# A change to a kernel

A Trainium2 kernel in raw Bass. Each change is traced through the code before it is run; then its result is given, and at the end why.

## The inputs

From the reference program:

~~~python
D_MODEL = 2048
BATCH = 1
SEQ = 256
DEPTH = 2
CHUNK = 64
N_MIXERS = 2
N_A = (DEPTH + 1) // 2
N_B = DEPTH // 2
RMS_EPS = 1e-6
A_HEAD = 64
A_HEADS = D_MODEL // A_HEAD
A_DECAY_LORA = max(32, int(round(1.8 * D_MODEL ** 0.5 / 32)) * 32)
A_AAA_LORA = max(32, int(round(1.8 * D_MODEL ** 0.5 / 32)) * 32)
A_MV_LORA = max(32, int(round(1.3 * D_MODEL ** 0.5 / 32)) * 32)
A_GATE_LORA = max(32, int(round(0.6 * D_MODEL ** 0.8 / 32)) * 32)
A_GN_EPS = A_HEAD * 1e-5
B_HEADS = 16
B_HEAD_DIM = 128
B_KV_RANK = 512
B_IDX_HEADS = 8
B_IDX_DIM = 128
TOPK_MAX = 256
Q_BLOCK = 128
B_Q_W = B_HEADS * B_HEAD_DIM
B_QI_W = B_IDX_HEADS * B_IDX_DIM
B_IN_W = B_Q_W + B_KV_RANK + B_QI_W + B_IDX_DIM + B_IDX_HEADS
B_SCALE = B_HEAD_DIM ** -0.5
B_IDX_W_SCALE = (B_IDX_HEADS ** -0.5) * (B_IDX_DIM ** -0.5)
D_FF = ((8 * D_MODEL // 3 + 255) // 256) * 256
kernel_name = 'hybrid_rwkv7_dsa_adaln_encoder'
~~~

## The kernel

This version passes the check below. Parts that the changes do not touch are left out, as marked.

~~~python
from contextlib import ExitStack
import concourse.bass as bass
from concourse import mybir
P = 128
T = 256
D = 2048
KT = D // P
FF = 5632
FT = FF // P
HD = 64
C = 64
NC = T // C
# ... lines 13 to 38 left out
PROLOGUE_ONLY = ("c_loaded", "rows_loaded", "x_loaded", "set", "ident", "blk", "mask_step", "masks", "sig_c", "silu_c", "x_even",
# ... lines 40 to 264 left out
class Program:
# ... lines 266 to 285 left out
    def s(self, name):
        if name not in self.sems:
            self.sems[name] = self.nc.alloc_semaphore(name)
        return self.sems[name]
    def arm(self, eng, names):
        for name in names:
            eng.sem_inc(self.s(name), 1)
    def layout(self):
# ... lines 294 to 319 left out
        self.ident, self.ones, self.blk = square("ident"), square("ones"), square("blk")
# ... lines 321 to 356 left out
        self.R = []
# ... lines 358 to 364 left out
        for j in range(2):
            b = {}
            for n in ("rho_al", "rho_al_now"):
# ... lines 368 to 370 left out
            for n in ("Xd", "Dd", "A1", "A2", "D2", "X2", "W", "E", "F", "B", "Vt", "Kt", "Bt"):
# ... lines 372 to 375 left out
            for n in ("Rr", "Uu", "S"):
# ... lines 377 to 397 left out
        self.ps = self.ctx.enter_context(nc.psum_tensor("ps", [P, 8, 512], F32))
# ... lines 399 to 430 left out
        last = None
# ... lines 432 to 476 left out
    def prologue(self, first):
        nc, s, ps, I = self.nc, self.s, self.ps, self.i
# ... lines 479 to 494 left out
        with nc.Block() as block:
# ... lines 496 to 508 left out
            def _(pool):
                self.arm(pool, LINEAR_ARMED)
                for t, v in ((self.ident, 0.0), (self.ones, 1.0), (self.blk, 0.0)):
# ... lines 512 to 515 left out
                nc.gpsimd.affine_select(out=self.ident[:], in_=self.ident[:], compare_op=ALU.not_equal, fill=1.0, base=0,
                                        pattern=[[-1, P]], channel_multiplier=1).then_inc(s("ident"), 1)
                pool.wait_ge(s("ident"), 1)
# ... lines 519 to 608 left out
            def _(pe):
                pe.wait_ge(s("ident"), 1)
                pe.wait_ge(s("rows_loaded"), 16 * len(rows))
                for n, (t, r, at) in enumerate(tables):
                    last = nc.tensor.transpose(ps[:, 4 + n // 4, (n % 4) * P:(n % 4) * P + r], self.prow[0:r, t, :],
                                               self.ident[0:r, 0:r])
                last.then_inc(s("rows_turned"), 1)
                pe.wait_ge(s("x_loaded"), 16)
                for n in range(8):
                    if n >= 4:
                        pe.wait_ge(s("x_even") if n % 2 == 0 else s("x_odd"), n // 2 - 1)
                    for mm in range(2):
                        for a in range(2):
                            last = nc.tensor.transpose(ps[:, n % 4, (2 * mm + a) * P:(2 * mm + a + 1) * P],
                                                       self.xin[:, a, (2 * n + mm) * P:(2 * n + mm + 1) * P], self.ident[:])
# ... lines 624 to 804 left out
    def loras(self, following):
        nc, s, ps, I = self.nc, self.s, self.ps, self.i
# ... lines 807 to 817 left out
        with nc.Block() as block:
# ... lines 819 to 858 left out
            def _(pe):
                for n, (units, kt, cols, banks, done) in ((0, ((0, 1), 8, 96, (4,), "lora_w")), (2, ((2, 3, 4, 5), 4, 256, (6, 7), "lora_g")),
                                                         (1, ((6, 7), 8, 96, (5,), "lora_a"))):
                    for u in units:
# ... lines 863 to 867 left out
                        for b, bank in enumerate(banks):
                            width = min(cols, P)
                            for kk in range(kt):
                                last = nc.tensor.matmul(ps[0:width, bank, 0:T], w[:, kk, b * P:b * P + width], self.lmix[n][:, k0 + kk, :],
# ... lines 872 to 899 left out
    def rwkv(self):
        nc, s, ps, R = self.nc, self.s, self.ps, self.R
        H = (slice(0, HD), slice(HD, P))
# ... lines 903 to 934 left out
        with nc.Block() as block:
# ... lines 936 to 975 left out
            def _(act):
                def copy(name, dst, src, scale=1.0):
                    nc.scalar.activation(dst, src, ACT.Copy, scale=scale).then_inc(s(name), 1)
                def prep_v(i):
                    for j in range(2):
                        b = R[j]
                        act.wait_ge(s(f"in_loaded{j}"), i * 16 + 16)
                        act.wait_ge(s("bd_zeroed"), 8)
                        past(act, i, "tok_V")
                        for h in range(2):
                            last = nc.scalar.activation(b["vb"][H[h], :, H[h]], chunks(b["in"][H[h], 2, :]), ACT.Copy)
# ... lines 987 to 1005 left out
                def stage_M(i, post):
                    for j in range(2) if post else ():
                        at(act, i - 1, "Yp", j)
                        at(act, i, "ka", j)
                        nc.scalar.activation(chunks(R[j]["q1"][H[0], :]), bank4(j, 0)[H[0], :, H[0]], ACT.Copy).then_inc(s("y0"), 1)
                    for j in range(2):
                        at(act, i, "M1", j)
                        copy("Pi_end", R[j]["Pi_end"][:, 0:NC], chunks(R[j]["Pi"][:])[:, :, C - 1])
                        copy("rho_al_now", R[j]["rho_al_now"][:].rearrange("p c q n -> p (c q n)"),
                             R[j]["rho_al"][:].rearrange("p c q n -> p (c q n)"))
                    for j in range(2):
                        at(act, i, "tokp_V", j)
                        copy("tok_V", R[j]["Vt"][:], bank4(j, 1))
                    for j in range(2) if post else ():
                        ycsq(i - 1, j)
                    for j in range(2):
                        at(act, i, "tokp_K", j)
                        copy("tok_K", R[j]["Kt"][:], bank4(j, 2))
# ... lines 1024 to 1035 left out
                def stage_N(i, prep):
                    for name, bank, dst in (("D2", 0, "D2"), ("X2", 1, "X2"), ("tok_B", 3, "Bt"), ("D4", 2, "Dd"), ("X4", 3, "Xd"),
                                            ("D8", 1, "D2"), ("T16", 3, "X2"), ("T32", 3, "X2")):
                        for j in range(2):
                            at(act, i, "tokp_B" if name == "tok_B" else name + "p", j)
                            copy(name, R[j][dst][:], bank4(j, bank), -1.0 if name == "tok_B" else 1.0)
# ... lines 1042 to 1052 left out
                def stage_C(i):
                    for c in range(NC):
                        for j in range(2):
                            act.wait_ge(s("Rp"), i * 8 + (2 * c + j + 1))
                            copy("R", R[j]["Rr"][:], ps[:, 4 * j + 2, c * P:(c + 1) * P])
                        if c < NC - 1:
                            for j in range(2):
                                act.wait_ge(s("Sp"), i * 6 + (2 * c + j + 1))
                                nc.scalar.activation(R[j]["S"][:], ps[:, 4 * j + 1, c * P:(c + 1) * P], ACT.Copy,
                                                     scale=R[j]["Pi_end"][:, c:c + 1]).then_inc(s("S"), 1)
# ... lines 1063 to 1072 left out
                for j in range(2):
                    at(act, L - 1, "Yp", j)
                    nc.scalar.activation(chunks(R[j]["q1"][H[0], :]), bank4(j, 0)[H[0], :, H[0]], ACT.Copy).then_inc(s("y0"), 1)
# ... lines 1076 to 1079 left out
            def _(dve):
                def tt(name, out, a, b, op):
                    nc.vector.tensor_tensor(out, a, b, op).then_inc(s(name), 1)
                def col(i, first, j):
                    return self.pv[:, bass.ds(i * 2 + (first + j), 1)]
                def prep_a(i):
                    for j in range(2):
# ... lines 1087 to 1089 left out
                        nc.vector.tensor_scalar(b["q1"][:], b["in"][:, 1, :], col(i, PV_KK, j), None, MUL).then_inc(s("q1"), 1)
# ... lines 1091 to 1095 left out
                def prep_b(i, j):
# ... lines 1097 to 1102 left out
                    nc.vector.tensor_scalar(b["k2"][:], a, col(i, PV_KA, j), self.omka[:, bass.ds(i * 2 + j, 1)], MUL, ADD).then_inc(s("t1"), 1)
# ... lines 1104 to 1107 left out
                    nc.vector.scalar_tensor_tensor(b["bon"][:], r, col(i, PV_RK, j), b["k2"][:], MUL, MUL).then_inc(s("rb"), 1)
# ... lines 1109 to 1115 left out
                def prep_d(i, j):
# ... lines 1117 to 1121 left out
                    past(dve, i, "rho_al_now")
                    past(dve, i, "tokp_B")
                    at(dve, i, "Px", j)
                    for name, dst, x_, y_ in (("al", b["rho_al"][:, :, 0], b["kk"], b["Px"]), ("rho", b["rho_al"][:, :, 1], None, b["Pi"])):
# ... lines 1126 to 1131 left out
                def product(name, dst, x_, y_):
                    for h in range(2):
                        last = nc.vector.tensor_tensor(dst[H[h], :, H[h]], chunks(x_[H[h], :]), chunks(y_[H[h], :]), MUL)
                    last.then_inc(s(name), 1)
                def stage_M(i, post):
                    for j in range(2):
# ... lines 1138 to 1140 left out
                        if post:
                            nc.vector.tensor_copy(chunks(b["q1"][H[1], :]), bank4(j, 0)[H[1], :, H[1]]).then_inc(s("y1"), 1)
                        nc.vector.memset(b["S"][:], 0.0).then_inc(s("S0"), 1)
                    for j in range(2):
                        b = R[j]
                        at(dve, i, "M2", j)
                        tt("B", b["B"][:], wide(j, 2, 0), bc(self.m_B), MUL)
                        tt("F", b["F"][:], wide(j, 2, 1), bc(self.m_F), MUL)
                    for j in range(2):
                        b = R[j]
                        at(dve, i, "M1", j)
                        tt("Xd", b["Xd"][:], wide(j, 0, 0), bc(self.m_Xd), MUL)
                        tt("E", b["E"][:], wide(j, 0, 1), bc(self.m_E), MUL)
                    for j in range(2):
                        b = R[j]
                        if post:
                            centred(i - 1, j)
                        at(dve, i, "Xd", j)
                        tt("P1", b["W"][:], bc(self.ident), b["Xd"][:], SUB)
                    for j in range(2):
                        b = R[j]
                        at(dve, i, "M3", j)
                        tt("Dd", b["Dd"][:], bank4(j, 0), bc(self.m_D), MUL)
                        tt("A1", b["A1"][:], bank4(j, 0), bc(self.m_A1), MUL)
                        tt("A2", b["A2"][:], bank4(j, 0), bc(self.m_A2), MUL)
                def centred(i, j):
                    at(dve, i, "meanp", j)
                    nc.vector.scalar_tensor_tensor(R[j]["kk"][:], ps[:, 4 * j + 3, 0:T], -1.0 / HD, R[j]["q1"][:], MUL, ADD).then_inc(s("yc"), 1)
                def gated(i):
                    for j in range(2):
                        b = R[j]
                        at(dve, i, "rsv", j)
                        tt("yn", b["q1"][:], b["kk"][:], b["Px"][:], MUL)
                    for j in range(2):
                        b = R[j]
                        at(dve, i, "yn", j)
                        nc.vector.tensor_scalar(b["q1"][:], b["q1"][:], col(i, PV_LNW, j), col(i, PV_LNB, j), MUL, ADD).then_inc(s("yln"), 1)
                    for j in range(2):
                        b = R[j]
                        at(dve, i, "yln", j)
                        at(dve, i, "bon_now", j)
                        tt("yb", b["q1"][:], b["q1"][:], b["bon_now"][:], ADD)
                    for j in range(2):
                        b = R[j]
                        at(dve, i, "yb", j)
                        dve.wait_ge(s(f"g_loaded{j}"), i * 16 + 16)
                        tt("yg", b["k2"][:], b["q1"][:], b["g"][:], MUL)
                    for j in range(2):
                        at(dve, i, "yg", j)
                        nc.vector.tensor_copy(self.hid_hi[:, bass.ds(i * 2 + j, 1), :], R[j]["k2"][:].unsqueeze(1)).then_inc(s("y_hi"), 1)
                    for j in range(2):
                        at(dve, i, "y_hi", j)
                        m = bass.ds(i * 2 + j, 1)
                        tt("y_lo", self.hid_lo[:, m, :], R[j]["k2"][:].unsqueeze(1), self.hid_hi[:, m, :].bitcast(F32), SUB)
                def stage_N(i, prep):
                    if prep:
                        prep_a(i + 1)
                    ada_half(dve, i, 9)
                    for name, bank, op, prev in (("P2", 0, ADD, "P1"), ("P3", 0, ADD, "P2"), ("P4", 2, ADD, "P3"), ("Z1", 1, None, None),
                                                 ("W32", 0, SUB, "P4"), ("Z2", 1, None, None), ("W64", 0, SUB, "W32")):
                        for j in range(2):
                            b = R[j]
                            at(dve, i, name + "p", j)
                            if op is None:
                                nc.vector.tensor_copy(b["Xd"][:], bank4(j, bank)).then_inc(s(name), 1)
                            else:
                                at(dve, i, prev, j)
                                tt(name, b["W"][:], b["W"][:], bank4(j, bank), op)
                        if prep and name in ("P2", "P3"):
                            prep_b(i + 1, 0 if name == "P2" else 1)
                        if prep and name == "W32":
                            prep_c(i + 1)
                        for n in {"P3": (10,), "P4": (11, 12), "Z1": (13, 14), "W32": (15,)}.get(name, ()):
                            ada_half(dve, i, n)
                    dve.wait_ge(s("ada_summed"), i + (sums0 + 1))
                    nc.vector.tensor_tensor(self.mod[:, bass.ds(i * 8 + 32, 8)], ps[:, 1, 0:8],
                                            self.pv[:, bass.ds(i * 8 + (PV_ADA + 32), 8)], ADD).then_inc(s("mod_ready"), 1)
                def stage_C(i, prep):
                    for c in range(NC):
                        for j in range(2):
                            dve.wait_ge(s("Up"), i * 8 + (2 * c + j + 1))
                            nc.vector.tensor_copy(R[j]["Uu"][:], ps[:, 4 * j + 3, c * P:(c + 1) * P]).then_inc(s("U"), 1)
                        if prep and c < 2:
                            prep_d(i + 1, c)
                            prep_e(i + 1, c)
                        if prep:
                            for n in ((), (), (0, 1, 2), (3, 4))[c]:
                                ada_half(dve, i + 1, n)
                for j in range(2):
                    for n in ("rho_al", "be", "ka", "vb"):
                        nc.vector.memset(R[j][n][:], 0.0).then_inc(s("bd_zeroed"), 1)
                dve.wait_ge(s("bd_zeroed"), 8)
                prep_a(0)
                for j in range(2):
                    prep_b(0, j)
                prep_c(0)
                for j in range(2):
                    prep_d(0, j)
                    prep_e(0, j)
                stage_M(0, False)
                for n in range(9):
                    ada_half(dve, 0, n)
                with dve.Fori(0, L - 1) as i:
                    stage_N(i, True)
                    stage_C(i, True)
                    stage_M(i + 1, True)
                    for n in range(5, 8):
                        ada_half(dve, i + 1, n)
                    gated(i)
                    ada_half(dve, i + 1, 8)
                stage_N(L - 1, False)
                stage_C(L - 1, False)
                for j in range(2):
                    at(dve, L - 1, "Yp", j)
                    nc.vector.tensor_copy(chunks(R[j]["q1"][H[1], :]), bank4(j, 0)[H[1], :, H[1]]).then_inc(s("y1"), 1)
                for j in range(2):
                    centred(L - 1, j)
# ... lines 1258 to 1266 stand in the diff
                        last = nc.tensor.transpose(ps[:, 4 * j + bank, c * P:(c + 1) * P], src[:, c], self.ident[:])
                    last.then_inc(s(name), 1)
                def prep(i):
                    for j in range(2):
                        b = R[j]
                        at(pe, i, "sq", j)
                        nc.tensor.matmul(ps[:, 4 * j + 2, 0:T], self.blk[:], b["kk"][:], start=True, stop=True)
                        at(pe, i, "rb", j)
# ... lines 1275 to 1282 stand in the diff
                def var(i, j):
                    at(pe, i, "ycsq", j)
                    nc.tensor.matmul(ps[:, 4 * j + 3, T:2 * T], self.blk[:], R[j]["rk"][:], start=True, stop=True).then_inc(s("varp"), 1)
                def stage_M(i, post):
                    for j in range(2):
# ... lines 1288 to 1304 stand in the diff
                        turn4("tokp_V", j, 1, R[j]["vb"])
                    for j in range(2):
                        at(pe, i, "F", j)
                        turn4("tokp_K", j, 2, R[j]["ka"])
                    for j in range(2) if post else ():
                        var(i - 1, j)
                steps = (
                    ("D2p", 0, "Xd", "Dd", ("A2",)), ("X2p", 1, "Dd", "Xd", ("tok_V",)), ("tokp_B", 3, "be", None, ()),
                    ("D4p", 2, "X2", "D2", ("D2", "X2", "tok_K")), ("X4p", 3, "D2", "X2", ("tok_B",)),
                    ("P2p", 0, "D2", "W", ("P1",)),
                    ("D8p", 1, "Xd", "Dd", ("D4", "X4")), ("P3p", 0, "Dd", "W", ("P2",)),
                    ("P4p", 2, "D2", "W", ("D8", "P3")),
                    ("T16p", 3, "W", None, ("P4",)), ("Z1p", 1, "A1", "W", ()),
                    ("W32p", 0, "X2", "Xd", ("T16", "Z1")),
                    ("T32p", 3, "W", None, ("W32",)), ("Z2p", 1, "A2", "W", ()),
                    ("W64p", 0, "X2", "Xd", ("T32", "Z2")),
                )
                def stage_N(i, more):
                    for name, bank, lhsT, rhs, needs in steps:
                        for j in range(2):
                            if name == "tokp_B":
                                past(pe, i, "lnv")
                            for n in needs:
                                at(pe, i, n, j)
# ... lines 1329 to 1334 stand in the diff
                    pe.wait_ge(s("ada_added"), i * 8 + 40)
                    for m in range(8):
                        for h in range(2):
                            last = nc.tensor.matmul(ps[:, 1, m:m + 1], self.ada_acc[:, (8 * h + m) * P:(8 * h + m + 1) * P],
                                                    self.ones[:, 0:1], start=h == 0, stop=h == 1)
                    last.then_inc(s("ada_summed"), 1)
                def stage_C(i, more):
                    for c in range(NC):
                        col = slice(c * P, (c + 1) * P)
                        for j in range(2):
                            b = R[j]
                            if c == 0:
                                at(pe, i, "S0", j)
                                at(pe, i, "rho_al_now", j)
                                if more:
# ... lines 1350 to 1380 stand in the diff
                stage_M(0, False)
                with pe.Fori(0, L - 1) as i:
                    stage_N(i, True)
                    stage_C(i, True)
                    stage_M(i + 1, True)
                stage_N(L - 1, False)
                stage_C(L - 1, False)
                for j in range(2):
                    at(pe, L - 1, "y0", j)
                    at(pe, L - 1, "y1", j)
                    mean(L - 1, j)
                for j in range(2):
                    var(L - 1, j)
    def ffn(self, layer, pieces, following):
        I = self.i
        w1, w3 = (I[n][layer].rearrange("(k p) n -> p k n", p=P) for n in ("f_w1", "f_w3"))
        w2 = I["f_w2"][layer]
        runs = ((0, 16), (16, 16), (32, 12))
        phases = []
        for t0, nt in runs:
            def up(i, u, t0=t0):
                q = u % 4
                return (w1 if u < 4 else w3)[:, q * UK:(q + 1) * UK, bass.ds(i * COLS + t0 * P, COLS)], (UK, COLS)
            phases.append((dict(source=up, size=UNIT), nt // 2, UK))
            phases.append((dict(source=self.unit_sources(w2[t0 * P:(t0 + nt) * P], nt // 4), size=nt // 4 * COLS), 4, nt // 4))
        for n, (phase, pairs, kt) in enumerate(phases):
            after = phases[n + 1][0] if n + 1 < len(phases) else following
            if n % 2 == 0:
                prepare = None if n else Normed(self, 6 * layer + 3, 6 * layer + 4)
                self.linear("up", phase, pairs, after, self.act, prepare, Glu(self, pairs), pieces[n])
            else:
                self.linear("down", phase, pairs, after, self.hid, None, AddGated(self, 6 * layer + 5, n == 5),
                            pieces[n], kt)
    def ffn_first(self, layer):
        w1, w3 = (self.i[n][layer].rearrange("(k p) n -> p k n", p=P) for n in ("f_w1", "f_w3"))
        def up(i, u):
            q = u % 4
            return (w1 if u < 4 else w3)[:, q * UK:(q + 1) * UK, bass.ds(i * COLS, COLS)], (UK, COLS)
        return dict(source=up, size=UNIT)
    def index_key(self, following):
        nc, s, ps = self.nc, self.s, self.ps
        s0, p0 = self.split_units, self.pairs
        self.split_units += 8
        self.pairs += 1
        n = 2 * 136
        with nc.Block() as block:
            @block.sync
            def _(sp):
                for u in range(RAW):
                    sp.wait_ge(s("unit_split"), s0 + u + 1)
                    self.load_unit(sp, u, following["source"](0, u))
            @block.scalar
            def _(act):
                for u in range(RAW):
                    self.split_hi(act, 0, u, s0, p0, n)
                act.wait_ge(s("unit_used"), s0 + 8)
                nc.scalar.activation(self.small_beside_proj[:, 0], ps[:, 4:6, T:2 * T], ACT.Copy).then_inc(s("key_small"), 1)
            @block.vector
            def _(dve):
                for u in range(RAW):
                    self.split_lo(dve, 0, u, s0, n)
                dve.wait_ge(s("key_small"), 1)
                nc.vector.tensor_tensor(self.kiw[:], ps[:, 4:6, 0:T], self.small_beside_proj[:, 0], ADD).then_inc(s("kiw"), 1)
            @block.tensor
            def _(pe):
                for u in range(RAW):
                    pe.wait_ge(s("unit_split"), s0 + u + 1)
                    self.multiply(u, 2, 2 * u, KT, 136, ((0, P), (8, 136)), self.act, (4, 5)).then_inc(s("unit_used"), 1)
    def index(self):
        nc, s, ps = self.nc, self.s, self.ps
        width = (P, T)
        jobs = [(qt, h) for h in range(IH) for qt in range(2)]
        barr = (self.barr[:, 0:P], self.barr[:, P:P + T])
        with nc.Block() as block:
            @block.scalar
            def _(act):
                for c in range(5):
                    if c >= 2:
                        act.wait_ge(s("isq_used"), c - 1)
                    src = self.proj[:, 16 + c, :] if c < 4 else self.kiw[:, 0, :]
                    nc.scalar.activation(self.tmp[:, c % 2, :], src, ACT.Square).then_inc(s("isq"), 1)
                for n, (bank, scale, dst) in enumerate(((6, 1.0 / KVR, self.rstd[:]), (7, 1.0 / P, self.tmp[:, 0, :]))):
                    act.wait_ge(s("isq_used"), 5)
                    nc.scalar.activation(dst, ps[:, bank, 0:T], ACT.Ln, scale=scale, bias=self.cst[:, 0:1]).then_inc(s("iln"), 1)
# ... lines 1465 to 1514 left out
            def _(pe):
# ... lines 1516 to 1520 left out
                for qt in range(2):
                    last = nc.tensor.transpose(ps[:, 7, qt * P:(qt + 1) * P], self.kiw[:, 1, qt * P:(qt + 1) * P], self.ident[:])
                last.then_inc(s("wq_turned"), 1)
                for kt in range(2):
                    for c in range(4):
                        pe.wait_ge(s("ckvn"), c + 1)
                        last = nc.tensor.transpose(ps[:, kt, c * P:(c + 1) * P], self.ckvn[:, c, kt * P:(kt + 1) * P], self.ident[:])
# ... lines 1528 to 1534 left out
    def heads(self):
        nc, s, ps, A = self.nc, self.s, self.ps, self.A
        parts = (slice(0, P), slice(P, P + T))
        with nc.Block() as block:
# ... lines 1539 to 1608 left out
            def _(pe):
                with pe.Fori(0, HEADS // 2) as i:
                    def w(name, j):
                        pe.wait_ge(s(name), i * 2 + (j + 1 + one(name)))
                    for j in range(2):
                        pe.wait_ge(s(f"uk_loaded{j}"), i * 16 + 16)
                        pe.wait_ge(s("pT"), i * 2 + 1)
                        for c in range(4):
                            last = nc.tensor.transpose(ps[:, 4 * j, c * P:(c + 1) * P], A[j]["uk"][:, c * P:(c + 1) * P], self.ident[:])
# ... lines 1618 to 1639 left out
                    for j in range(2):
                        w("probs", j)
                        for n, col in enumerate((0, P, 2 * P)):
                            last = nc.tensor.transpose(ps[:, 4 * j, n * P:(n + 1) * P], A[j]["prf"][:, col:col + P], self.ident[:])
# ... lines 1644 to 1651 left out
    def final(self):
        nc, s, ps = self.nc, self.s, self.ps
        n0 = self.norms
        with nc.Block(no_gpsimd_drain=True) as block:
# ... lines 1656 to 1678 left out
            def _(pe):
                self.sum_squares(pe, n0)
                for k in range(KT):
# ... lines 1682 to 1684 left out
                    for a in range(2):
                        last = nc.tensor.transpose(ps[:, k % 4, a * P:(a + 1) * P], self.nt[:, k % 2, a * P:(a + 1) * P], self.ident[:])
# ... lines 1687 to 1776 left out
~~~

## The check

Each version is built for the chip and then run in the instruction-level simulator with its race detector on. The run must end, and the outputs must be finite and agree with the reference within bounds. A version can fail by a data race, a semaphore race, a deadlock, NaN or inf, wrong values, a read of memory that it has not written, or a refusal by the build. The simulator fills memory that was never written with NaN and refuses most reads of bytes that still belong to an earlier tile. The race detector takes semaphore waits and drains, with what follows from them, as order. Queue order serves between TensorE's matmuls and transposes, except in the row-tile case below; on another engine it does not order a compute instruction's write after an earlier compute instruction's read, whatever the distance. It also counts as data races, when nothing orders them, two engines on one PSUM bank and 32-partition quadrant, reads included; two matmuls from different row tiles of one tiling mode into one bank and quadrant; and two Pool instructions in which different Q7 cores both read or both write the same 16 partitions, the cores being counted from each operand's start partition. A wait on an engine's compute instruction covers its earlier compute instructions. Most reads of SBUF or PSUM bytes last written under another tensor's name are refused, padding included.

## Change 1, to the kernel above

~~~diff
--- before.py
+++ after.py
@@ -1258,9 +1258,15 @@
                 gated(L - 1)
             @block.tensor
             def _(pe):
+                def go():
+                    pe.sem_inc(s("go"), 1)
+                def both(o, lhsT, rhs, start=True, stop=True):
+                    for h in H:
+                        last = nc.tensor.matmul(o[h, ..., h], lhsT[h, h], rhs[h, ..., h], start=start, stop=stop, skip_group_check=True)
+                    return last
                 def mm4(name, j, bank, lhsT, rhs):
                     for c in range(NC):
-                        last = nc.tensor.matmul(ps[:, 4 * j + bank, c * P:(c + 1) * P], lhsT[:, c], rhs[:, c], start=True, stop=True)
+                        last = both(ps[:, 4 * j + bank, c * P:(c + 1) * P], lhsT[:, c], rhs[:, c])
                     last.then_inc(s(name), 1)
                 def turn4(name, j, bank, src):
                     for c in range(NC):
@@ -1275,8 +1281,8 @@
                         nc.tensor.matmul(ps[:, 4 * j + 2, T:2 * T], self.blk[:], b["bon"][:], start=True, stop=True).then_inc(s("rbs"), 1)
                 def products(name, i, j, bank, lhsT):
                     for c in range(NC):
-                        last = nc.tensor.matmul(ps[:, 4 * j + bank + c // 2, (c % 2) * 256:(c % 2 + 1) * 256], lhsT[:, c],
-                                                R[j]["rho_al"][:, c].rearrange("p q n -> p (q n)"), start=True, stop=True)
+                        last = both(ps[:, 4 * j + bank + c // 2, (c % 2) * 256:(c % 2 + 1) * 256].rearrange("p (q n) -> p q n", q=2),
+                                    lhsT[:, c], R[j]["rho_al"][:, c])
                     last.then_inc(s(name), 1)
                 def mean(i, j):
                     nc.tensor.matmul(ps[:, 4 * j + 3, 0:T], self.blk[:], R[j]["q1"][:], start=True, stop=True).then_inc(s("meanp"), 1)
@@ -1288,17 +1294,20 @@
                         at(pe, i, "ka", j)
                         if not post:
                             at(pe, i, "bon", j)
+                        go()
                         products("M2", i, j, 2, R[j]["ka"])
                     for j in range(2):
                         if post:
                             past(pe, i, "y0")
                             past(pe, i, "y1")
+                            go()
                         products("M1", i, j, 0, R[j]["be"])
                     for j in range(2) if post else ():
                         at(pe, i, "F", j)
                         mean(i - 1, j)
                     for j in range(2):
                         at(pe, i, "E", j)
+                        go()
                         mm4("M3", j, 0, R[j]["rho_al"][:, :, 0], R[j]["be"])
                     for j in range(2):
                         at(pe, i, "vb", j)
@@ -1329,6 +1338,8 @@
                             if rhs is None:
                                 turn4(name, j, bank, R[j][lhsT])
                             else:
+                                if needs:
+                                    go()
                                 mm4(name, j, bank, R[j][lhsT], R[j][rhs])
                         if more and name == "W32p":
                             prep(i + 1)
@@ -1350,31 +1361,37 @@
                                     at(pe, i + 1, "bon", j)
                             else:
                                 pe.wait_ge(s("S"), i * 6 + (2 * (c - 1) + j + 1))
+                            go()
                             o = ps[:, 4 * j + 2, col]
-                            nc.tensor.matmul(o, b["B"][:, c], b["Vt"][:, c], start=True, stop=False)
-                            nc.tensor.matmul(o, b["rho_al_now"][:, c, 0], b["S"][:], start=False, stop=True).then_inc(s("Rp"), 1)
+                            both(o, b["B"][:, c], b["Vt"][:, c], start=True, stop=False)
+                            both(o, b["rho_al_now"][:, c, 0], b["S"][:], start=False, stop=True).then_inc(s("Rp"), 1)
                         for j in range(2):
                             b = R[j]
                             o = ps[:, 4 * j, col]
                             if c == 0:
                                 at(pe, i, "W64", j)
-                            nc.tensor.matmul(o, b["Vt"][:, c], b["F"][:, c], start=True, stop=False)
-                            nc.tensor.matmul(o, b["S"][:], b["rho_al_now"][:, c, 1], start=False, stop=False)
+                                go()
+                            both(o, b["Vt"][:, c], b["F"][:, c], start=True, stop=False)
+                            both(o, b["S"][:], b["rho_al_now"][:, c, 1], start=False, stop=False)
                             pe.wait_ge(s("R"), i * 8 + (2 * c + j + 1))
-                            nc.tensor.matmul(ps[:, 4 * j + 3, col], b["W"][:, c], b["Rr"][:], start=True, stop=True).then_inc(s("Up"), 1)
+                            go()
+                            both(ps[:, 4 * j + 3, col], b["W"][:, c], b["Rr"][:], start=True, stop=True).then_inc(s("Up"), 1)
                         for j in range(2):
                             b = R[j]
                             if c < NC - 1:
                                 o = ps[:, 4 * j + 1, col]
                                 if c == 0 and j == 0:
                                     pe.wait_ge(s("mod_ready"), i + (sums0 + 1))
-                                nc.tensor.matmul(o, b["Kt"][:, c], b["Vt"][:, c], start=True, stop=False)
-                                nc.tensor.matmul(o, self.ident[:], b["S"][:], start=False, stop=False)
+                                    go()
+                                both(o, b["Kt"][:, c], b["Vt"][:, c], start=True, stop=False)
+                                both(o, self.ident[:], b["S"][:], start=False, stop=False)
                                 pe.wait_ge(s("U"), i * 8 + (2 * c + j + 1))
-                                nc.tensor.matmul(o, b["Bt"][:, c], b["Uu"][:], start=False, stop=True).then_inc(s("Sp"), 1)
+                                go()
+                                both(o, b["Bt"][:, c], b["Uu"][:], start=False, stop=True).then_inc(s("Sp"), 1)
                             else:
                                 pe.wait_ge(s("U"), i * 8 + (2 * c + j + 1))
-                            last = nc.tensor.matmul(ps[:, 4 * j, col], b["Uu"][:], b["E"][:, c], start=False, stop=True)
+                                go()
+                            last = both(ps[:, 4 * j, col], b["Uu"][:], b["E"][:, c], start=False, stop=True)
                             if c == NC - 1:
                                 last.then_inc(s("Yp"), 1)
                 prep(0)
~~~

### Trace

1. The hunks, in order.
   - Hunk 1 adds `go()`, a PE increment of a new semaphore "go". It adds `both()`, two 64-row, 64-column matmuls on `o[h, ..., h]`, `lhsT[h, h]`, `rhs[h, ..., h]`. `mm4` now uses `both`.
   - Hunk 2: `products` (M1, M2) uses `both`, with the PSUM slice seen as [P, 2, 128].
   - Hunk 3: `go()` before M2, before M1 when `post`, and before M3.
   - Hunk 4: `go()` before each step with `needs` and an `rhs`.
   - Hunk 5: all recurrence matmuls of `stage_C` (banks 4j to 4j+3) use `both`, with `go()` after waits.

2. Shapes. `H = (slice(0, HD), slice(HD, P))` gives 0:64 and 64:128. For `mm4`, `lhsT[:, c]` is [128, 128], so h=1 takes partitions 64:128 and columns 64:128. The output is partitions 64:128, columns c·128+64 to c·128+128.
   For `products` with c=3, j=1, bank=2, the bank is 6+1=7 and the columns are 256:512. As [P, 2, 128] the output for h=1 is [64, 2, 64], and `R[j]["rho_al"][:, c]` is [P, 2, 128], giving the same [64, 2, 64].
   `self.ident[:]` cut to [h, h] is a 64 identity. `rho_al[:, :, 0]` indexed by `[:, c]` is [P, 128]. Shapes agree. The operands remain SBUF in and PSUM out, starting at partitions 0 or 64, and each output stays inside one bank.

3. Does dropping the off-diagonal products change the mathematics? `rho_al`, `be`, `ka` and `vb` are zeroed ("bd_zeroed" to 8). `product` and the `vb` copy visibly write only `[H[h], :, H[h]]`. For block-diagonal operands the product is block diagonal, and each block needs only its own two blocks, which is what `both` computes.

4. The PSUM off-diagonal quarter now keeps old contents. Who reads it? `copy(name, R[j][dst][:], bank4(j, bank))` takes full tiles into D2, X2, Dd, Xd, and DVE adds whole banks into `W`. `R`, `U` and `S` copies are full as well.
   Each later matmul use of these goes through `both`, which reads [h, h] only. The Y output is read as `bank4(j, 0)[H[0], :, H[0]]` and `[H[1], :, H[1]]`. The full-width `blk` matmuls read `kk`, `bon`, `q1` and `rk`, which come from those diagonal Y blocks or from inputs, not from the junk.

5. One full reader remains: `turn4` for T16p and T32p, over `W`. Old values at W[64:128, 0:64] move to the other off-diagonal block. If a transpose is counted as a product with the identity, a finite stale value contributes times zero. The results go to `X2`, used as `lhsT[h, h]`. Finite junk therefore cannot reach a diagonal block. It does not grow either: `W` restarts at P1 each trip, and no `both` accumulates off the diagonal.

6. Was that quarter ever written? Banks 0 to 3 are filled by the prologue transposes: `n % 4`, and four 128-column blocks on 128 partitions. Banks 2 and 6 are filled by `prep(0)` over 0:T and T:2T. Banks 4, 5 and 7 depend on the linear phases before `rwkv`, whose lines are left out. All belong to the one tensor `ps`, so no name changes. The printed lines do not show columns T:2T of 4, 5 and 7 being written early, nor that they are not; this stays a small residual risk for NaN.

7. Accumulation bits. The PSUM page of the Trainium skill says a start clears the bank over the quadrants written, and groups in different quadrants are independent. h=0 writes quadrants 0 and 1, h=1 writes 2 and 3. In `stage_C` at c=0, j=0, bank 2 gets start h0, start h1, add h0, add h1. The second start does not touch the first half's bits.
   Bank 0 gets start, add S, then after U the E add; no other start falls into bank 0 between them, and the next start there is c=1. Bank 1 likewise ends with Bt before c=1.

8. Do the two row tiles collide in one bank? They share a bank but not a quadrant: partitions 0:64 against 64:128. The check asks for the same bank and quadrant, so this is not counted.

9. Completion. `both` returns the h=1 matmul and `then_inc` sits there. Does h=0 finish first? The TensorE page of the Trainium skill states that matmuls end in program order even when tiles overlap, so one increment on the last is sound. The check also lets a wait on it cover earlier instructions.

10. Can h=1 escape a wait met in front of h=0? Each wait directly before a `both` is followed by `go()`, so it is met before either half is issued. The list: M2 after "ka" and "bon"; M1 after "y0", "y1"; M3 after "E"; steps with `needs`; Rp after "S0" or "S"; W64 at c=0; "R"; "mod_ready"; "U" in both branches.
   Calls without it have no new wait, among them M1 on the first trip, Z1p, Z2p, F/Vt for c>0, and Kt/Vt except at c=0, j=0. Z1p follows T16p, whose full-row transposes have met "P4" for both j.

11. Ordering across row tiles and between full and half tiles in one bank. Bank 3: M2 writes, DVE reads F, PE waits "F" before `mean`. X4p precedes T16p, and "X4" is waited at D8p; T32 is waited at W64p before Up.
   Bank 2: tokp_K then D4p needs "tok_K"; P4p is waited at T16p before `prep(i + 1)`; Rp waits "bon" of i+1.
   Bank 1: tokp_V then X2p needs "tok_V"; D8 is waited at P4p before Z1p; Z2 before W64p; the ada sums before Kt/Vt through "mod_ready".
   Bank 0: M1 then M3 through "E"; M3 then D2p through "A2"; P2p after "D2" waited at D4p; P3p, W32p and W64p each after the earlier reader. Last trip: Yp, then y0 and y1, with `mean` behind them. Accumulations inside one half stay in one row tile, where queue order serves.

12. The "go" semaphore has no wait, so no wait can be met wrongly. Its count per trip is 6 + 20 + (8+2+8+1+8) = 53. Nothing printed resets or compares it. It is one new semaphore; the total allocated is not printed.

13. Weighing. The riskiest new access is the full-tile read of off-diagonal PSUM that `both` no longer writes; every later product reads `lhsT[h, h]` and `rhs[h, ..., h]`, which closes it for values. Row-tile ordering is closed by the separate quadrants of step 8, and the order against the banks' readers by the consumer waits of step 11. What remains is early NaN in banks 4, 5 or 7 and the builder's acceptance of ellipsis indexing, neither supported by a printed line. The forecast is a pass.

Verdict before the run: it passes the check (chance of passing: 77 in 100).

### Result

The version read memory that it had not written, or went out of bounds.

~~~text
RuntimeError: Attempt to read data for psum tensor ps (id: 1) accessed memory that's partially uninitialized
~~~

## Trying a fix

Step 6 found this as a residual risk: "tensor ps (id: 1)" is "partially uninitialized" because `both` leaves off-diagonal quarters unwritten, likely in banks 4, 5 or 7, under full reads through `wide` or `bank4`. Zeros must stand there before PE starts.

~~~diff
--- before.py
+++ after.py
@@ -1228,4 +1228,6 @@
                                 ada_half(dve, i + 1, n)
                 for j in range(2):
+                    for bank in range(4):
+                        nc.vector.memset(ps[:, 4 * j + bank, :], 0.0)
                     for n in ("rho_al", "be", "ka", "vb"):
                         nc.vector.memset(R[j][n][:], 0.0).then_inc(s("bd_zeroed"), 1)
@@ -1395,4 +1397,5 @@
                             if c == NC - 1:
                                 last.then_inc(s("Yp"), 1)
+                pe.wait_ge(s("bd_zeroed"), 8)
                 prep(0)
                 stage_M(0, False)
~~~

Eight fp32 memsets write all of `ps` ahead of the last "bd_zeroed" increments, and PE waits for 8 before its first matmul, so every full read finds written, finite data. No count changes and no semaphore is added. The new risk is a memset racing with a reader of the preceding block, which likely ends in a barrier, since `index` reads `self.proj` without a wait. A row-tile race hidden by the first fault remains possible. Chance of passing: 80 in 100.

The patched version passed the check.

The pass confirms that memory left unwritten was the fault, and that writing all of `ps` first cures it; the patched version was not run on a chip. It does not show which bank was read. The memsets of banks 0 to 3 repeat what the prologue filled, and the added PE wait, not tested alone, may be more order than needed. The `both` split stays whole. The barrier in the forecast was a guess at left-out lines.

## Why change 1 failed

The check refuses a read of PSUM bytes never written, even if no result uses their value; the rule is in its own text. Before the change, the 128-row matmuls wrote all four quarters of each block, the off-diagonal ones as zeros, ahead of every full-width reader.

On a chip, the PSUM page says a fresh process reads 0.0 and later kernels find leftovers. Finite leftovers never enter a `[h, h]` operand. A leftover NaN reaching `turn4` of `W` is not settled; not run.

The trace in hindsight. Step 6 went wrong. It reached the place, found no printed write for "columns T:2T of 4, 5 and 7", and then filed it as "a small residual risk for NaN". It treated an unwritten read only as a risk of NaN values, though the check's text lists such a read as a failure by itself.

Step 6 also passed over two printed lines when it said that banks 4, 5 and 7 depend on lines left out: `ps[0:width, bank, 0:T]` in `loras`, which is 96 partitions wide in banks 4 and 5 and 128 wide in banks 6 and 7, and the prologue's transposes into `ps[:, 4 + n // 4, ...]`, whose number and widths are not printed.

Step 4 listed only some of the full readers: it left out the masked `tt` reads of `wide(j, 2, ...)` and `wide(j, 0, ...)`, which come first, and those of `bank4(j, 0)` after M3. It tested only the mathematics. Step 13 then weighed "for values" as enough. The count of 53 "go" increments per trip in step 12 holds, and the pass of the patched version shows no row-tile fault behind the first one.

To carry over. When a change narrows what a write covers, as when a full-tile matmul is split into diagonal blocks, check for each reader still taking the whole tile that some line wrote the omitted part first; unused values do not excuse the read in this check.
